# A change to a kernel

A Trainium2 kernel in Tile for eight cores. Each change is traced through the code before it is run; then its result is given, and at the end why.

## The inputs

From the reference program:

~~~python
D_MODEL = 1024
BATCH = 1
SEQ = 1024
DEPTH = 1
GRID_W = 64
CTX_LEN = 256
N_MOD = 6
MLSTM_HEADS = 4
MLSTM_DQK = 128
MLSTM_DV = 256
MLSTM_CHUNK = 64
CONV_K = 5
DIFF_HEADS = 8
DIFF_HEAD_DIM = 64
Q_BLOCK = 128
ROPE_BASE = 10000.0
ROPE_AXIS_DIM = DIFF_HEAD_DIM // 2
ROPE_FREQS = ROPE_AXIS_DIM // 2
FFN_HIDDEN = -(-8 * D_MODEL // (3 * 256)) * 256
M_QK_W = MLSTM_HEADS * MLSTM_DQK
M_V_W = MLSTM_HEADS * MLSTM_DV
M_GATES = 4 * MLSTM_HEADS
DA_W = DIFF_HEADS * 2 * DIFF_HEAD_DIM
IN_SIZES = (M_QK_W, M_QK_W, M_V_W, M_V_W, M_GATES, DA_W, DA_W, DA_W, D_MODEL, D_MODEL)
IN_WIDTH = sum(IN_SIZES)
IN_SPLIT_POINTS = tuple(int(s) for s in np.cumsum(IN_SIZES)[:-1])
kernel_name = 'hybrid_mlstm_diffattn_dit_block'
_drawn_inputs = setup_float32
def setup_float32(seed: int = 0) -> dict:
    key = jax.random.key(0)
    ks = jax.random.split(key, 32)
    def nrm(k, shape, s):
        return jax.random.normal(k, shape, jnp.float32) * s
    fg_base = jnp.linspace(3.0, 6.0, MLSTM_HEADS, dtype=jnp.float32)[None, :]
    b_gate = jnp.concatenate([
        nrm(ks[9], (DEPTH, MLSTM_HEADS), 0.1),
        fg_base + nrm(ks[10], (DEPTH, MLSTM_HEADS), 0.1),
        nrm(ks[11], (DEPTH, MLSTM_HEADS), 0.1),
        fg_base + nrm(ks[12], (DEPTH, MLSTM_HEADS), 0.1)], axis=-1)
    return {
        'x': nrm(ks[0], (BATCH, SEQ, D_MODEL), 1.0),
        'c': nrm(ks[1], (BATCH, D_MODEL), 1.0),
        'ctx': nrm(ks[2], (BATCH, CTX_LEN, D_MODEL), 1.0),
        'c_ctx': nrm(ks[3], (D_MODEL,), 1.0),
        'w_mod': nrm(ks[4], (DEPTH, D_MODEL, N_MOD * D_MODEL), D_MODEL ** -0.5),
        'b_mod': nrm(ks[5], (DEPTH, N_MOD * D_MODEL), 0.02),
        'norm1': 1.0 + nrm(ks[6], (DEPTH, D_MODEL), 0.02),
        'norm2': 1.0 + nrm(ks[7], (DEPTH, D_MODEL), 0.02),
        'w_in': nrm(ks[8], (DEPTH, D_MODEL, IN_WIDTH), D_MODEL ** -0.5),
        'b_gate': b_gate,
        'conv_w': nrm(ks[13], (DEPTH, CONV_K, 2 * M_QK_W), CONV_K ** -0.5),
        'conv_b': nrm(ks[14], (DEPTH, 2 * M_QK_W), 0.02),
        'mlstm_norm': 1.0 + nrm(ks[15], (DEPTH, M_V_W), 0.02),
        'q_norm': 1.0 + nrm(ks[16], (DEPTH, DIFF_HEAD_DIM), 0.02),
        'k_norm': 1.0 + nrm(ks[17], (DEPTH, DIFF_HEAD_DIM), 0.02),
        'lam_vecs': nrm(ks[18], (DEPTH, 4, DIFF_HEAD_DIM), 0.1),
        'diff_norm': 1.0 + nrm(ks[19], (DEPTH, 2 * DIFF_HEAD_DIM), 0.02),
        'w_branch_a': nrm(ks[20], (DEPTH, M_V_W, D_MODEL), M_V_W ** -0.5),
        'w_branch_b': nrm(ks[21], (DEPTH, DA_W, D_MODEL), DA_W ** -0.5),
        'w_out': nrm(ks[22], (DEPTH, D_MODEL, D_MODEL), D_MODEL ** -0.5),
        'w_ffn_in': nrm(ks[23], (DEPTH, D_MODEL, 2 * FFN_HIDDEN), D_MODEL ** -0.5),
        'w_ffn_out': nrm(ks[24], (DEPTH, FFN_HIDDEN, D_MODEL), FFN_HIDDEN ** -0.5),
    }
def setup_float32(seed=0):
    import zlib
    import numpy as np
    out = dict(_drawn_inputs(seed))
    spreads = {}
    factors = {'norm1': 8.0,
     'norm2': 11.518,
     'conv_b': 200.0,
     'mlstm_norm': 94.022,
     'q_norm': 8.0,
     'k_norm': 8.0,
     'diff_norm': 80.003}
    for name, (base, spread) in spreads.items():
        noise = np.random.default_rng([zlib.crc32(name.encode()), seed]).standard_normal(out[name].shape)
        drawn = base * np.exp(spread * noise) if base else spread * noise
        out[name] = jnp.asarray(drawn.astype(out[name].dtype))
    for name, factor in factors.items():
        out[name] = (out[name] * factor).astype(out[name].dtype)
    return out
def setup_inputs():
    return {k: jnp.asarray(v).astype(jnp.bfloat16) for k, v in setup_float32(0).items()}
~~~

## The kernel

This version passes the check below. Parts that the changes do not touch are left out, as marked.

~~~python
import contextlib
import math
import ml_dtypes
import numpy as np
import concourse.bass as bass
from concourse import mybir
BF = mybir.dt.bfloat16
F32 = mybir.dt.float32
F16 = mybir.dt.float16
AF = mybir.ActivationFunctionType
ALU = mybir.AluOpType
AX = mybir.AxisListType
GROUPS = [list(range(8))]
EPS = 1e-6
DBG = None
def input_shard_spec():
    r = ("core_a", "core_b", "hbm")
    return {"c": (None, r), "c_ctx": (r,), "w_mod": (None, r, None)}
def _bf(a):
    return np.ascontiguousarray(np.asarray(a, np.float32).astype(ml_dtypes.bfloat16))
def _consts():
    d = np.arange(128)
# ... lines 23 to 49 left out
def kernel(tc, ins, outs):
    nc = tc.nc
    V, S, T, P, Y = nc.vector, nc.scalar, nc.tensor, nc.gpsimd, nc.sync
    def dump(name, ap):
        if DBG is not None:
            t = nc.dram_tensor("dbg_" + name, list(ap.shape), ap.dtype)
            nc.sync.dma_start(out=t[:], in_=ap)
            DBG.append(name)
# ... lines 58 to 69 left out
    ):
        turn = [0]
        def ps(shape, dt=F32, tag="a", name=None):
            if tag == "a3":
                tag = "aac"[turn[0] % 3]
                turn[0] += 1
            return pp.tile(shape, dt, tag=tag, bufs={"a": 2, "b": 2, "c": 1, "acc": 3}[tag], name=name or tag)
        def w8(pool, n, shape, name):
            return pool.tile(shape, BF, tag="w", bufs=n, name=name)
        cb = cp.tile([128, 1536], BF, name="cb")
        cf = cp.tile([128, 512], F32, name="cf")
        selt = cp.tile([42, 10, 128], BF, name="selt")
# ... lines 82 to 87 left out
        ident16 = cp.tile([128, 128], F16, name="ident16")
        tri = [cf[:, 128:256], cf[:, 256:384]]
        onesf = cf[:, 384:512]
        epsb = cp.tile([128, 6], F32, name="epsb")
        modT = kp.tile([128, 16, 2], F32, name="modT")
        modT2 = kp.tile([128, 32], F32, name="modT2")
        g2bc = kp.tile([128, 1024], F32, name="g2bc")
        vec1 = kp.tile([128, 56], F32, name="vec1")
        vec2 = kp.tile([128, 18], F32, name="vec2")
        vecr1 = kp.tile([56, 128], BF, name="vecr1")
        vecr2 = kp.tile([18, 128], BF, name="vecr2")
        A = kp.tile([128, 16], F32, name="A")
        A2 = kp.tile([128, 8], F32, name="A2")
        lamt = kp.tile([128, 4], F32, name="lamt")
        hcb = kp.tile([128, 1], F32, name="hcb")
        mn8 = kp.tile([128, 1], F32, name="mn8")
        xoT = kp.tile([128, 8, 128], BF, name="xoT")
        gmsg = kp.tile([128, 8, 3, 128], F16, name="gmsg")
        gall = kp.tile([128, 8, 3, 128], F16, name="gall")
        hAmsg = kp.tile([128, 8, 128], BF, name="hAmsg")
        hBmsg = kp.tile([128, 8, 128], BF, name="hBmsg")
        hAall = kp.tile([128, 8, 128], BF, name="hAall")
        hBall = kp.tile([128, 8, 128], BF, name="hBall")
        def exchange(dst, src, name, ns=None, **pat):
            with tc.collective(replica_groups=GROUPS, shared_outs=[dst], sems=1, stream=name) as cc:
                (recv,) = cc.sems
                inc = cc.remote_dma_broadcast_einops(dst, src, remote_sem=recv, **pat)
                kw = {} if ns is None else {"expected_ns": ns}
                cc.wait_inc(recv, inc, acquire=[dst], **kw)
        def after(dma, *srcs):
            for src in srcs:
                tc.add_manual_dep(dma.ins, src.ins.name,
                                  mybir.DependencyInfo(mybir.DependencyClass.Sync, mybir.DependencyReason.DATA),
                                  reason="keep the queues free for the exchange")
            return dma
        def act_set(name):
            return tc.keep_in_program_order(nc.scalar.preload_act_table_set(name))
        A2A = dict(rearrange="R p S f -> S p R f")
        AG = dict(repeat="R p f -> S p R f")
# ... lines 127 to 130 left out
        ):
            qaug = [mp.tile([128, 1024], F16, name="q1aug"), mp.tile([128, 1024], F16, name="q2aug")]
            kaug = [mp.tile([128, 1280], F16, name="k1aug"), mp.tile([128, 1280], F16, name="k2aug")]
            VV = mp.tile([128, 10, 2, 130], BF, name="VV")
            g16 = mp.tile([128, 10, 16], F32, name="g16")
            qT = mp.tile([128, 1024], F16, name="qT")
            kT = mp.tile([128, 1280], F16, name="kT")
            ktok = mp.tile([128, 10, 128], F16, name="ktok")
            chunks = [(0, 512), (512, 512), (1024, 256)]
            with tc.sbuf_pool(name="pa", bufs=1) as pa:
                xnT = pa.tile([128, 8, 1280], F16, name="xnT")
                Wt = pa.tile([128, 6, 8, 128], BF, name="Wt")
                Wv = pa.tile([128, 8, 272], BF, name="Wv")
                wma = pa.tile([128, 2048], BF, tag="wma", bufs=1, name="wma")
                wmb = pa.tile([128, 4096], BF, name="wmb")
                xall = pa.tile([128, 10, 1024], BF, tag="big", bufs=1, name="xall")
                cs = mp.tile([128, 2048], F16, tag="cs", bufs=1, name="cs")
                ct = pa.tile([128, 2], BF, name="ct")
                sc = pa.tile([128, 2], F16, name="sc")
                lamr = mp.tile([128, 256], BF, name="lamr")
                bg = pa.tile([128, 16], BF, name="bg")
                diag = pa.tile([128, 5, 128], F16, name="diag")
# ... lines 153 to 162 left out
                def x_load(t):
                    return Y.dma_start(out=xall[:, t:t + 2, :], in_=xv[:, t:t + 2, :] if t < 8 else cv)
# ... lines 165 to 168 left out
                sg = pa.tile([128, 2], F32, name="sg")
# ... lines 170 to 173 left out
                def mod_part(wm, nj, ni, name):
                    mine = pa.tile([128, nj * ni], F32, name="mine_" + name)
                    gat = mp.tile([128, 8, nj * ni], F32, name="gat_" + name)
                    pm = ps([128, nj * ni], tag="b", name="pm")
                    for j in range(nj):
                        T.matmul(pm[:, j * ni:(j + 1) * ni], wm[:, j * 128:(j + 1) * 128], sc[:, 0:ni],
                                 start=True, stop=True)
                    cpy = V.tensor_copy(mine[:], pm[:])
                    exchange(gat[:], mine[:], "mod_" + name, None, **AG)
                    return gat, cpy
                gat, mine_a = mod_part(wma, 16, 2, "a")
                qkb = pa.tile([128, 2568], F16, tag="wma", bufs=1, name="qkb")
# ... lines 186 to 209 left out
                ssq = pa.tile([128, 10], F32, name="ssq")
                rst = pa.tile([128, 10], F32, name="rst")
# ... lines 212 to 215 left out
                for n_ in (4, 4, 2):
                    dt_ = pa.tile([128, 4, 128], F16, tag="sq", bufs=2, name="dx")
                    dx += [dt_[:, u, :] for u in range(n_)]
                def square(t, eng):
                    if eng is S:
                        junk = pa.tile([128, 1024], BF, tag="junk", bufs=1, name="junk")
                        S.activation(out=junk[:], in_=xt[t], func=AF.Square, accum_out=ssq[:, t:t + 1])
                    else:
                        junk = pa.tile([128, 1024], BF, tag="junk2", bufs=1, name="junk2")
                        eng.scalar_tensor_tensor(junk[:], xt[t], 1.0, xt[t], op0=ALU.mult, op1=ALU.mult, accum_out=ssq[:, t:t + 1])
                def rstd(t0):
                    S.activation(out=rst[:, t0:t0 + 2], in_=ssq[:, t0:t0 + 2], func=AF.Ln, scale=1.0 / 1024, bias=epsb[:, 5:6])
                    S.activation(out=rst[:, t0:t0 + 2], in_=rst[:, t0:t0 + 2], func=AF.Exp, scale=-0.5)
                def diagonal(t0):
                    for t in (t0, t0 + 1):
                        V.tensor_scalar_mul(dx[t], ident16[:], rst[:, t:t + 1])
                pxs = {}
                def px_mm(c0, cn):
                    for k in range(8):
                        px = ps([128, 512], tag=("a3", "acc")[k % 2], name="px")
                        for u in range(cn // 128):
                            t = c0 // 128 + u
                            T.matmul(px[:, u * 128:(u + 1) * 128], xt[t][:, k * 128:(k + 1) * 128], dx[t], start=True, stop=True)
                        pxs[k] = px
                        yield k
                def px_out(c0, cn, k, eng):
                    i = 0 if c0 < 1024 else 1
                    o_ = xnT[:, k, c0:c0 + cn]
                    if eng is S:
                        S.activation(out=o_, in_=pxs[k][:, 0:cn], func=AF.Identity,
                                     scale=A[:, i * 8 + k:i * 8 + k + 1], bias=mv[:, i, k:k + 1])
                    else:
                        V.tensor_scalar(o_, pxs[k][:, 0:cn], A[:, i * 8 + k:i * 8 + k + 1], mv[:, i, k:k + 1],
                                        op0=ALU.mult, op1=ALU.add)
                def transposed(c0, cn, extra):
                    for k in px_mm(c0, cn):
                        px_out(c0, cn, k, (V, S)[k % 2 if k < 6 or cn > 256 else 1])
                        for fn, *args in extra.get(k, ()):
                            fn(*args)
                def vd_tile(t, tag="a3"):
                    p_ = ps([128, 272], tag=tag, name="pvd")
                    for k in range(8):
                        T.matmul(p_[:], xnT[:, k, t * 128:(t + 1) * 128], Wv[:, k, :], start=(k == 0), stop=(k == 7))
                    S.copy(VV[:, t, :, 0:128], p_[:, 0:256].rearrange("p (a b) -> p a b", a=2))
                    S.copy(g16[:, t, :], p_[:, 256:272])
# ... lines 261 to 286 left out
                def w_slice(dst, base):
                    after(Y.dma_start(out=dst, in_=wv_[:, :, bass.ds(pid * 128 + base, 128)]), gate)
# ... lines 289 to 304 left out
                xo = pa.tile([128, 1024], BF, tag="junk2", bufs=1, name="xo")
                after(Y.dma_start(out=xo[:], in_=x_in[bass.ds(pid * 128, 128), :]), gate)
                def proj_fm(sl, c0, cn, name, tag="a3"):
                    p_ = ps([128, 512], tag=tag, name=name)
                    for k in range(8):
                        T.matmul(p_[:, 0:cn], Wt[:, sl, k, :], xnT[:, k, c0:c0 + cn], start=(k == 0), stop=(k == 7))
                    return p_
                roff = [2, 514, 1030]
                def pqk(n):
                    (c0, cn), ro = chunks[n], roff[n]
                    p_ = proj_fm(0, c0, cn, "pqk", "b")
                    S.copy(qkraw[:, ro:ro + cn], p_[:, 0:cn])
# ... lines 317 to 335 left out
                def dq_proj(isk, n):
                    c0, cn = chunks[n]
                    p_ = proj_fm(1 + isk, c0, cn, "pdq", "a3")
                    qg = pa.tile([128, 512], F16, tag="qg", bufs=2, name="qg")
                    if isk:
                        S.activation(out=qg[:, 0:cn], in_=p_[:, 0:cn], func=AF.Identity, scale=vec2[:, 16:17])
                    else:
                        V.tensor_scalar_mul(qg[:, 0:cn], p_[:, 0:cn], vec2[:, 15:16])
                    sq = pa.tile([128, 512], BF, tag="sq", bufs=2, name="sq")
                    S.activation(out=sq[:, 0:cn], in_=p_[:, 0:cn], func=AF.Square)
                    qks[isk, n] = qg, sq
                def dq_rope(isk, n):
# ... lines 348 to 351 left out
                    rq = pa.tile([128, 512], F32, tag="ftmp", bufs=4, name="rq")
# ... lines 353 to 356 left out
                    if c0 < 1024:
                        pr = ps([128, 512], tag="acc", name="pr")
                        T.matmul(pr[:, 0:cn], rot, qg[:, 0:cn], start=True, stop=True)
                        t1 = pa.tile([128, 512], F32, tag="ftmp", bufs=4, name="t1")
                        t2 = pa.tile([128, 512], F32, tag="ftmp", bufs=4, name="t2")
# ... lines 362 to 369 left out
                def xo_mm():
                    po = ps([128, 8, 128], BF, tag="b", name="po")
                    for k in range(8):
                        T.transpose(po[:, k, :], xo[:, k * 128:(k + 1) * 128], ident)
                    S.copy(xoT[:], po[:])
                def mod_rest():
                    box["gat2"] = mod_part(wmb, 32, 1, "b")[0]
                mx = mp.tile([128, 2, 8, 3], F32, name="mx")
                ya = mp.tile([128, 8, 128], F16, name="ya")
                mneg = mp.tile([128, 2, 8], F32, name="mneg")
                mnb = mp.tile([128, 2, 8], BF, name="mnb")
                NB1 = 36
                units = [(4 * g + t, j, hd) for g in range(2) for j in range(3) for t in range(4) for hd in range(2)]
                def max_units(us, tag):
                    for t, j, hd in us:
                        c0, cn = chunks[j]
                        p_ = ps([128, 512], tag=tag, name="pS")
                        T.matmul(p_[:, 0:cn], qaug[hd][:, t * 128:(t + 1) * 128], kaug[hd][:, c0:c0 + cn],
                                 start=True, stop=True)
                        V.tensor_reduce(mx[:, hd, t, j:j + 1], p_[:, 0:cn], axis=AX.X, op=ALU.max)
                def max_done(g):
                    V.tensor_reduce(mneg[:, :, 4 * g:4 * g + 4], mx[:, :, 4 * g:4 * g + 4, :], axis=AX.X, op=ALU.max)
                    V.tensor_scalar_mul(mnb[:, :, 4 * g:4 * g + 4], mneg[:, :, 4 * g:4 * g + 4], -1.0)
                def max_rows(g, tag):
                    for hd in range(2):
                        r = (64, 0)[hd]
                        p_ = ps([128, 512], tag=tag, name="pmx")
                        for u in range(4):
                            T.matmul(p_[r:r + 1, u * 128:(u + 1) * 128], mnb[:, hd, 4 * g + u:4 * g + u + 1], ident,
                                     start=True, stop=True)
                        S.mul(qaug[hd][r:r + 1, g * 512:(g + 1) * 512], p_[r:r + 1, :], 1.0 / 64)
                hh = pid // 2
                def ktok_mm(t):
                    if t % 5 == 0:
                        box["k"] = ps([128, 5, 128], F16, tag="b", name="pk")
                    T.transpose(box["k"][:, t % 5, :], kT[:, t * 128:(t + 1) * 128], ident16[:])
                    if t % 5 == 4:
                        S.copy(ktok[:, t - 4:t + 1, :], box["k"][:])
                def ga_mm(j, c0, k, evac=True):
                    if k == 0:
                        box["g"] = ps([128, 512], tag="a3", name="pga")
                    T.matmul(box["g"][:], Wt[:, 3 + j, k, :], xnT[:, k, c0:c0 + 512], start=(k == 0), stop=(k == 7))
                    if k == 7 and evac:
                        ga_out(j, c0)
                def ga_out(j, c0):
                    gdst = gmsg[:, c0 // 128:c0 // 128 + 4, j, :]
                    S.activation(out=gdst, in_=box["g"][:].rearrange("p (a b) -> p a b", a=4), func=AF.Tanh, scale=0.5)
                    if j == 0:
                        V.tensor_scalar(gdst, gdst, 1.0, mn8[:], op0=ALU.add, op1=ALU.mult)
                def ga_raw(j, c0, ks):
                    for k in ks:
                        ga_mm(j, c0, k, False)
                    if 7 in ks:
                        S.copy(gmsg[:, c0 // 128:c0 // 128 + 4, j, :], box["g"][:].rearrange("p (a b) -> p a b", a=4))
                IG = mp.tile([128, 2, 10], F32, name="IG")
                LF = mp.tile([128, 2, 10], F32, name="LF")
                fx = mp.tile([128, 2, 10], F32, name="fx")
                ab = mp.tile([128, 2, 10], F32, name="ab")
                bcs = mp.tile([128, 2, 10], F32, name="bcs")
                a_ = mp.tile([128, 2, 10], F32, name="a_")
                bL = mp.tile([1, 2, 10], F32, name="bL")
                aT = mp.tile([10, 2, 128], F32, name="aT")
                Gm = [mp.tile([10, 128], F32, name=f"G{d}") for d in range(2)]
                gL = mp.tile([1, 2, 10], F32, name="gL")
                mr = mp.tile([1, 2, 11], F32, name="mr")
                mrow = mp.tile([1, 4, 10], F32, name="mrow")
                bc = mp.tile([128, 4, 10], F32, name="bc")
                pcs = mp.tile([10, 2], F32, name="pcs")
                pcl = mp.tile([10, 2], F32, name="pcl")
                Mrow = [mp.tile([10, 128], F32, name=f"M{d}") for d in range(2)]
                Mhl = [mp.tile([42, 128], BF, name=f"Mhl{d}") for d in range(2)]
# ... lines 441 to 443 left out
                def gsel(g, t0, tn):
                    return gs[:, g, t0:t0 + tn, bass.ds(hh, 1)].rearrange("p t o -> p (t o)")
                def gates_0():
                    V.tensor_tensor(g16[:], g16[:], bg[:].unsqueeze(1).to_broadcast([128, 10, 16]), op=ALU.add)
                    for dst, g0 in ((IG, 0), (fx, 1)):
                        V.tensor_copy(dst[:, 0, 0:2], gsel(g0, 8, 2))
                        V.tensor_copy(dst[:, 0, 2:10], gsel(g0, 0, 8))
                        V.tensor_copy(dst[:, 1, :], gsel(g0 + 2, 0, 10))
                    with tc.issue_after(lnset.ins):
                        S.activation(out=ab[:], in_=fx[:], func=AF.Abs)
                        S.activation(out=ab[:], in_=ab[:], func=AF.Exp, scale=-1.0)
                        S.activation(out=ab[:], in_=ab[:], func=AF.Ln, bias=1.0)
                    V.scalar_tensor_tensor(LF[:], fx[:], 0.0, ab[:], op0=ALU.min, op1=ALU.subtract)
                def gates_1():
                    pb_ = ps([128, 2, 10], tag="b", name="pcs")
                    for d in range(2):
                        T.matmul(pb_[:, d, :], tri[d], LF[:, d, :], start=True, stop=True)
                    V.tensor_copy(bcs[:], pb_[:])
                    V.tensor_sub(a_[:], IG[:], bcs[:])
                    prow = ps([1, 2, 10], tag="b", name="prow")
                    T.matmul(prow[:], onesf[:, 0:1], LF[:], start=True, stop=True)
                    V.tensor_copy(bL[:], prow[:])
                def gates_2():
                    pt_ = ps([10, 2, 128], tag="b", name="paT")
                    for d in range(2):
                        T.transpose(pt_[:, d, :], a_[:, d, :], identf)
                    V.tensor_copy(aT[:], pt_[:])
                    V.tensor_tensor_scan(Gm[0][:], aT[:, 0, :], aT[:, 0, :], -1e30, op0=ALU.max, op1=ALU.max)
                    V.tensor_tensor_scan(Gm[1][:, ::-1], aT[:, 1, ::-1], aT[:, 1, ::-1], -1e30, op0=ALU.max, op1=ALU.max)
# ... lines 473 to 496 left out
                def gates_5():
                    pMt = ps([128, 2, 10], tag="a3", name="pMt")
                    for d in range(2):
                        T.transpose(pMt[:, d, :], Mrow[d][:], identf[0:10, 0:10])
                    V.tensor_copy(Mt[:], pMt[:])
                lsc = math.log(128.0 ** -0.5)
                Mt = mp.tile([128, 2, 10], F32, name="Mt")
                ir = [mp.tile([10, 128], F16, name=f"ir{d}") for d in range(2)]
                emn = mp.tile([128, 2, 10], F32, name="emn")
                wsx = mp.tile([128, 2, 10], F32, name="wsx")
                dec = mp.tile([128, 2, 10], F32, name="dec")
                abias = mp.tile([128, 2, 10], F32, name="abias")
                def gates_6():
                    V.tensor_scalar(pcl[:], pcs[:], lsc, None, op0=ALU.add)
                    for d in range(2):
                        S.activation(out=ir[d][:], in_=Mrow[d][:], func=AF.Exp, scale=-1.0, bias=pcl[:, d:d + 1])
                    V.tensor_add(emn[:], bcs[:], Mt[:])
                    S.activation(out=emn[:], in_=emn[:], func=AF.Exp, scale=-1.0)
                    V.tensor_sub(wsx[:], a_[:], bc[:, 2:4, :])
                    S.activation(out=wsx[:], in_=wsx[:], func=AF.Exp)
                    V.tensor_sub(dec[:], bc[:, 0:2, :], bc[:, 2:4, :])
                    S.activation(out=dec[:], in_=dec[:], func=AF.Exp)
                    V.tensor_scalar(abias[:], a_[:], lsc, None, op0=ALU.add)
                def conv(n):
                    (c0, cn), ro = chunks[n], roff[n]
                    p_ = ps([128, 512], tag="acc", name="pcv")
                    for tap in range(5):
                        T.matmul(p_[:, 0:cn], diag[:, tap, :], qkraw[:, ro + tap - 2:ro + tap - 2 + cn],
                                 start=(tap == 0), stop=(tap == 4))
                    th = pa.tile([128, 512], F32, tag="ftmp", bufs=4, name="th")
                    hu = pa.tile([128, 512], F32, tag="ftmp", bufs=4, name="hu")
                    S.activation(out=th[:, 0:cn], in_=p_[:, 0:cn], func=AF.Tanh, scale=0.5, bias=hcb[:])
                    V.tensor_scalar(hu[:, 0:cn], p_[:, 0:cn], 0.5, hcb[:], op0=ALU.mult, op1=ALU.add)
                    V.scalar_tensor_tensor(qkc[:, c0:c0 + cn], th[:, 0:cn], 1.0, hu[:, 0:cn], op0=ALU.add, op1=ALU.mult)
# ... lines 531 to 535 left out
                qkall = pa.tile([128, 8, 1280], F16, tag="big", bufs=1, name="qkall")
# ... lines 537 to 573 left out
                sdq = mp.tile([128, 4096], BF, tag="cs", bufs=1, name="sdq")
                SD = {(hf, d): sdq[:, (2 * hf + d) * 512:(2 * hf + d + 1) * 512] for hf in range(2) for d in range(2)}
# ... lines 576 to 578 left out
                wvt = mp.tile([128, 9, 2, 129], BF, name="wvt")
                def m_weigh(n_):
                    for d in range(2):
                        s_ = seq[d][n_]
                        P.tensor_scalar_mul(wvt[:, n_, d, :], VV[:, nat[d][s_], 0, 0:129], wsx[:, d, s_:s_ + 1])
                def m_scores(hf):
                    psS = ps([128, 512], tag="b", name="psS")
                    for u in range(4):
                        c = hf * 4 + u
                        T.matmul(psS[:, u * 128:(u + 1) * 128], kT[:, c * 128:(c + 1) * 128], qT[:, c * 128:(c + 1) * 128],
                                 start=True, stop=True)
                    sS = pa.tile([128, 512], F32, tag="ftmp", bufs=4, name="sS")
                    S.copy(sS[:], psS[:])
                    box["sS"] = sS
                def m_decay(hf, d):
                    pD = ps([128, 512], tag="b", name="pD")
                    T.matmul(pD[:], ident, mask4[d], start=True, stop=False)
                    for u in range(4):
                        s_ = nat[d].index(hf * 4 + u)
                        sub = pD[:, u * 128:(u + 1) * 128]
                        T.matmul(sub, selt[:, s_, :], Mhl[d][:], start=False, stop=(u == 3))
                    Dt = pa.tile([128, 512], BF, tag="sq", bufs=2, name="Dt")
                    for u in range(4):
                        s_ = nat[d].index(hf * 4 + u)
                        S.activation(out=Dt[:, u * 128:(u + 1) * 128], in_=pD[:, u * 128:(u + 1) * 128], func=AF.Exp,
                                     bias=abias[:, d, s_:s_ + 1])
                    (V, P)[d].tensor_mul(SD[hf, d], box["sS"][:], Dt[:])
                def m_inter(d, hf):
                    pQ = ps([128, 512], tag="b", name="pQ")
                    for u in range(4):
                        T.matmul(pQ[:, u * 128:(u + 1) * 128], selt[0:10, nat[d].index(hf * 4 + u), :], ir[d][:], start=True, stop=True)
                    V.tensor_mul(qi[d][:, hf * 512:(hf + 1) * 512], pQ[:], qT[:, hf * 512:(hf + 1) * 512])
                todo = []
                def ga_all(j, c0):
                    return [(0.22, ga_mm, (j, c0, k)) for k in range(8)]
                def copies():
                    S.copy(qT[:], qkall[:, bass.ds(hh, 1), 0:1024].rearrange("p o f -> p (o f)"))
                    S.copy(kT[:], qkall[:, bass.ds(hh + 4, 1), :].rearrange("p o f -> p (o f)"))
                todo.append((0.0, ga_out, (1, 0)))
                todo += ga_all(1, 512)[0:4]
                todo.append((0.2, gates_3, ()))
                todo += ga_all(1, 512)[4:8]
                todo.append((0.0, copies, ()))
                todo += ga_all(0, 0)[0:2]
                todo.append((0.2, gates_4, ()))
                todo += ga_all(0, 0)[2:8]
                todo.append((0.2, gates_5, ()))
                todo.append((0.0, gates_6, ()))
                todo += [(0.08, ktok_mm, (t,)) for t in range(10)]
                for t in range(9):
                    todo.append((0.0, m_weigh, (t,)))
                dwork = [(0.3, m_scores, (0,)), (0.8, m_decay, (0, 0)), (0.3, m_inter, (0, 0)), (0.8, m_decay, (0, 1)), (0.3, m_inter, (1, 0)), (0.5, mod_rest, ()),
                         (0.3, m_scores, (1,)), (0.8, m_decay, (1, 0)), (0.3, m_inter, (0, 1)), (0.8, m_decay, (1, 1)), (0.3, m_inter, (1, 1))]
                fill = ga_all(0, 512) + [(0.4, xo_mm, ())] + ga_all(2, 0) + ga_all(2, 512)
                while dwork or fill:
                    todo += dwork[0:1] + fill[0:4]
                    dwork, fill = dwork[1:], fill[4:]
                period = sum(c for c, _, _ in todo) / ((NB1 - 3) // 3)
                sofar, n_ = -0.5, 3
                for cost, fn, args in todo:
                    if fn is gates_3:
                        box["hold"] = True
                    if not box.get("hold") and n_ < NB1 and sofar >= (n_ // 3 - 1) * period:
                        max_units(units[n_:n_ + 3], "acc")
                        n_ += 3
                        if n_ == 27:
                            max_done(0)
                    if n_ >= NB1 - 3 and "rows" not in box:
                        box["rows"] = True
                        max_rows(0, "a3")
                    if fn is ga_mm and args == (2, 512, 7):
                        ga_mm(2, 512, 7)
                        act_set("natural_log_exp_and_others")
                        continue
                    fn(*args)
                    if fn is gates_4:
                        box["hold"] = False
                    sofar += cost
                assert n_ == NB1 and box["rows"]
                late.close()
                region.close()
                gat2 = box["gat2"]
                exchange(gall[:].rearrange("p r j f -> p r (j f)"), gmsg[:].rearrange("p r j f -> p r (j f)"), "gates", 5000, **A2A)
            dump("q1", qaug[0][0:64, :])
            dump("k2", kaug[1][64:128, :])
            dump("VV", VV[:])
            dump("g16", g16[:])
            dump("qT", qT[:])
            dump("gall", gall[:])
            dump("modT2", modT2[:])
            w2 = stack.enter_context(tc.sbuf_pool(name="w2", bufs=1, reuse_waits="tile"))
            wfi = ins["w_ffn_in"][0].rearrange("(k p) c -> p k c", p=128)
            wfo = ins["w_ffn_out"][0].rearrange("(k p) c -> p k c", p=128)
            N1, N2 = 5, 7
            w_ = w8(w2, N2, [128, 4, 1024], "w_out1")
            Y.dma_start(out=w_[:], in_=ins["w_out"][0].rearrange("(k p) c -> p k c", p=128)[:, 4:8, :])
            wab.append(w_)
            wi, wo = [], []
            def load_wi(pool, n, gate=None):
                gI = len(wi)
                wt = w8(pool, n, [128, 2, 8, 256], f"wi{gI}")
                for s_ in range(2):
                    dma = Y.dma_start(out=wt[:, s_], in_=wfi[:, :, s_ * 2816 + gI * 256:s_ * 2816 + gI * 256 + 256])
                    if gate is not None:
                        after(dma, gate)
                wi.append(wt)
            def load_wo(pool, n):
                q = len(wo)
                j, i = q // 3, q % 3
                nk = (8, 8, 6)[i]
                wt = w8(pool, n, [128, 8, 512], f"wo{q}")
                Y.dma_start(out=wt[:, 0:nk], in_=wfo[:, 8 * i:8 * i + nk, j * 512:(j + 1) * 512])
                wo.append(wt)
            for _ in range(4):
                load_wi(w2, N2)
            with tc.sbuf_pool(name="pb", bufs=1, reuse_waits="tile") as pb:
                early = [pb.tile([128, 512], BF, tag="PT", bufs=6, name="PT") for _ in range(6)]
                NUM = pb.tile([128, 8, 2, 129], F32, tag="NUM", bufs=1, name="NUM")
                hb_ = pb.tile([128, 8, 128], BF, tag="hb_", bufs=1, name="hb_")
                def m_state(n_):
                    pk_ = ps([128, 2, 129], tag="b", name="pkv")
                    for d in range(2):
                        T.matmul(pk_[:, d, :], ktok[:, nat[d][seq[d][n_]], :], wvt[:, n_, d, :], start=True, stop=True)
                    Cn = pb.tile([128, 2, 129], F32, tag="C", bufs=2, name="Cn")
                    if n_ == 0:
                        V.tensor_copy(Cn[:], pk_[:])
                    else:
                        for d in range(2):
                            s_ = seq[d][n_]
                            V.scalar_tensor_tensor(Cn[:, d, :], box["C"][:, d, :], dec[:, d, s_:s_ + 1], pk_[:, d, :],
                                                   op0=ALU.mult, op1=ALU.add)
                    box["C"] = Cn
                    Cb = pb.tile([128, 2, 129], BF, tag="Cb", bufs=3, name="Cb")
                    V.tensor_copy(Cb[:], Cn[:])
                    box["Cb", n_] = Cb
                def m_out(n_):
                    m = n_ - 2
                    po_ = ps([128, 2, 129], tag="b", name="pnum")
                    for d in range(2):
                        t = nat[d][seq[d][n_]]
                        T.matmul(po_[:, d, :], SD[t // 4, d][:, (t % 4) * 128:(t % 4 + 1) * 128], VV[:, t, 0, 0:129], start=True, stop=False)
                        T.matmul(po_[:, d, :], qi[d][:, t * 128:(t + 1) * 128], box["Cb", n_ - 1][:, d, :], start=False, stop=True)
                    S.copy(NUM[:, m], po_[:])
                def m_fin(m0):
                    if True:
                        rr = pb.tile([128, 4, 2], F32, tag="rr", bufs=2, name="rr")
                        den = NUM[:, m0:m0 + 4, :, 128]
                        V.scalar_tensor_tensor(rr[:], den, -1.0, den, op0=ALU.mult, op1=ALU.max)
                        V.tensor_max(rr[:, :, 0], rr[:, :, 0], emn[:, 0, 2 + m0:6 + m0])
                        V.tensor_max(rr[:, :, 1], rr[:, :, 1], emn[:, 1, 4 - m0:8 - m0][:, ::-1])
                        V.reciprocal(rr[:], rr[:])
                        for d in range(2):
                            (V, P)[d].tensor_mul(NUM[:, m0:m0 + 4, d, 0:128], NUM[:, m0:m0 + 4, d, 0:128],
                                                 rr[:, :, d].unsqueeze(2).to_broadcast([128, 4, 128]))
                        if m0 == 4:
                            V.tensor_add(hb_[:], NUM[:, :, 0, 0:128], NUM[:, ::-1, 1, 0:128])
                def m_send():
                    ph = ps([128, 8, 128], BF, tag="a", name="ph")
                    for t in range(8):
                        T.transpose(ph[:, t, :], hb_[:, t, :], ident)
                    V.tensor_copy(hAmsg[:], ph[:])
                    exchange(hAall[:], hAmsg[:], "hA", None, **A2A)
                aunits = [(0, kt, hd) for kt in range(10) for hd in range(2)] + [(1, kt, hd) for hd in range(2) for kt in range(10)]
                PTs, accs = {}, {}
                place = [[(0, 0), (0, 1), (0, 2), (1, 0), (1, 1), (1, 2), (2, 0), (2, 1)],
                         [(0, 0), (0, 1), (0, 2), (2, 0), (1, 0), (1, 1), (1, 2), (3, 0)]]
                def a_score(i):
                    g, kt, hd = aunits[i]
                    p_ = ps([128, 512], name="pE")
                    T.matmul(p_[:], kaug[hd][:, kt * 128:(kt + 1) * 128], qaug[hd][:, g * 512:(g + 1) * 512], start=True, stop=True)
                    PT = early.pop(0) if early else pb.tile([128, 512], BF, tag="PT", bufs=6, name="PT")
                    S.activation(out=PT[:], in_=p_[:], func=AF.Exp)
                    PTs[i] = PT
                def a_value(i):
                    g, kt, hd = aunits[i]
                    if g not in accs:
                        accs[g] = [ps([128, 3, 129], tag="bbc"[q] if g else "acc", name=f"acc{q}") for q in range(3)]
                    if g and hd and len(accs[g]) == 3:
                        box["pot", 0] = ps([128, 4, 128], BF, tag="acc", name="pot")
                        accs[g].append(ps([128, 3, 129], tag="acc", name="acc3"))
                    acc = accs[g]
                    for u in range(4):
                        q = hd * 4 + u
                        b_, s_ = place[g][q]
                        T.matmul(acc[b_][:, s_, :], PTs[i][:, u * 128:(u + 1) * 128], VV[:, kt, 1, 0:129],
                                 start=(kt == 0 and s_ == 0), stop=(kt == 9), skip_group_check=True)
                def den(g, q0, q1, rl):
                    q = q0
                    while q < q1:
                        b_, s_ = place[g][q]
                        n_ = sum(1 for p in place[g][q:q1] if p[0] == b_)
                        V.reciprocal(rl[:, q:q + n_], accs[g][b_][:, s_:s_ + n_, 128])
                        q += n_
                def att_first(g):
                    rl = pb.tile([128, 9], F32, tag="rl", bufs=2, name="rl")
                    o_ = pb.tile([128, 4, 128], F32, tag="o_", bufs=1, name="o_")
                    den(g, 0, 4, rl)
                    for u in range(4):
                        b_, s_ = place[g][u]
                        V.tensor_scalar_mul(o_[:, u, :], accs[g][b_][:, s_, 0:128], rl[:, u:u + 1])
                    box["o", g] = o_, rl
                def att_second(g):
                    o_, rl = box["o", g]
                    den(g, 4, 8, rl)
                    V.tensor_scalar_mul(rl[:, 4:8], rl[:, 4:8], lamt[:, 2:3])
                    osq = pb.tile([128, 4, 128], F32, tag="osq", bufs=1, name="osq")
                    oss = pb.tile([128, 4], F32, tag="oss", bufs=2, name="oss")
                    for u in range(4):
                        i = 4 + u
                        b_, s_ = place[g][i]
                        V.scalar_tensor_tensor(o_[:, u, :], accs[g][b_][:, s_, 0:128], rl[:, i:i + 1], o_[:, u, :],
                                               op0=ALU.mult, op1=ALU.add)
                    for u in range(4):
                        if g and u < 3:
                            S.activation(out=osq[:, u, :], in_=o_[:, u, :], func=AF.Square, accum_out=oss[:, u:u + 1])
                        else:
                            V.scalar_tensor_tensor(osq[:, u, :], o_[:, u, :], 1.0, o_[:, u, :], op0=ALU.mult, op1=ALU.mult,
                                                   accum_out=oss[:, u:u + 1])
                    box["oss", g] = oss
                def att_norm(g):
                    o_, oss = box["o", g][0], box["oss", g]
                    S.activation(out=oss[:], in_=oss[:], func=AF.Ln, scale=1.0 / 128, bias=epsb[:, 5:6])
                    S.activation(out=oss[:], in_=oss[:], func=AF.Exp, scale=-0.5)
                    ob = pb.tile([128, 4, 128], BF, tag="ob", bufs=1, name="ob")
                    if g:
                        V.tensor_mul(ob[:, 0:2], o_[:, 0:2], oss[:, 0:2].unsqueeze(2).to_broadcast([128, 2, 128]))
                        for u in (2, 3):
                            S.activation(out=ob[:, u, :], in_=o_[:, u, :], func=AF.Copy, scale=oss[:, u:u + 1])
                    else:
                        V.tensor_mul(ob[:], o_[:], oss[:].unsqueeze(2).to_broadcast([128, 4, 128]))
                    box["ob", g] = ob
                def att_send(g):
                    ob = box["ob", g]
                    pt_ = box["pot", 0] if g == 0 else ps([128, 4, 128], BF, tag="acc", name="pot")
                    for u in range(4):
                        T.transpose(pt_[:, u, :], ob[:, u, :], ident)
                    V.tensor_scalar(hBmsg[:, 4 * g:4 * g + 4, :], pt_[:], vec2[:, 17:18], 1.0 - (0.8 - 0.6 * math.exp(0.0)),
                                    op0=ALU.mult, op1=ALU.mult)
                rounds = [(m_state, (0,)), (m_state, (1,)), (m_state, (2,))]
                for n_ in range(2, 10):
                    rounds.append((m_out, (n_,)))
                    if n_ < 8:
                        rounds.append((m_state, (n_ + 1,)))
                rest = [(max_units, (units[n_:n_ + 2], "b")) for n_ in range(NB1, 48, 2)]
                def mod_done():
                    V.tensor_reduce(modT2[:], gat2[:].rearrange("p r f -> p f r"), axis=AX.X, op=ALU.add)
                    V.tensor_add(modT2[:], modT2[:], vec1[:, 24:56])
                    V.tensor_scalar_mul(modT2[:, 0:8], modT2[:, 0:8], 0.5)
                    V.tensor_scalar(A2[:], modT2[:, 16:24], 1.0, 32.0, op0=ALU.add, op1=ALU.mult)
                    V.tensor_mul(A2[:], A2[:], vec2[:, 0:8])
                hsq = pb.tile([128, 8, 128], BF, name="hsq")
                rsA = pb.tile([128, 4, 128], F32, name="rsA")
                hg = pb.tile([128, 8, 128], F32, tag="NUM", bufs=1, name="hg")
                hAn = pb.tile([128, 8, 128], BF, tag="hb_", bufs=1, name="hAn")
                def ha_square():
                    gate = V.tensor_mul(hsq[:], hAall[:], hAall[:])
                    load_wi(w2, N2, gate)
                    load_wi(w2, N2, gate)
                def ha_sum():
                    pss_ = ps([128, 4, 128], tag="acc", name="pss")
                    for h in range(4):
                        for j in range(2):
                            T.matmul(pss_[:, h, :], onesb, hsq[:, 2 * h + j, :], start=(j == 0), stop=(j == 1))
                    S.activation(out=rsA[:], in_=pss_[:], func=AF.Ln, bias=epsb[:, 1:2])
                    S.activation(out=rsA[:], in_=rsA[:], func=AF.Exp, scale=-0.5)
                def ha_gate():
                    V.tensor_mul(hg[:], hAall[:], gall[:, :, 0, :])
                def ha_scale():
                    for j in range(2):
                        V.tensor_mul(hAn[:].rearrange("p (h j) f -> p h j f", j=2)[:, :, j, :],
                                     hg[:].rearrange("p (h j) f -> p h j f", j=2)[:, :, j, :], rsA[:])
                def fm_half(w_, rhs, name, hf, tag="a", p_=None, us=range(4)):
                    p_ = ps([128, 4, 128], tag=tag, name=name) if p_ is None else p_
                    for u in us:
                        c = hf * 4 + u
                        for k in range(8):
                            T.matmul(p_[:, u, :], w_[k // 4][:, k % 4, c * 128:(c + 1) * 128], rhs[:, k, :],
                                     start=(k == 0), stop=(k == 7))
                    return p_
                def ya_half(hf, u0=0, u1=4):
                    box["ya", hf] = fm_half(wab[0:2], hAn, "pya", hf, "acc", box.get(("ya", hf)), range(u0, u1))
                def ya_out(hf):
                    V.scalar_tensor_tensor(ya[:, 4 * hf:4 * hf + 4, :], gall[:, 4 * hf:4 * hf + 4, 1, :], 1.0, box["ya", hf][:], op0=ALU.add, op1=ALU.mult)
                lp = pb.tile([128, 2, 64], F32, name="lp")
                lv = lamr[:].rearrange("p (a b) -> p a b", b=64)
                def lam_sums():
                    for j in range(2):
                        V.tensor_mul(lp[:, j, :], lv[:, 2 * j, :], lv[:, 2 * j + 1, :])
                    V.tensor_reduce(lamt[:, 0:2], lp[:], axis=AX.X, op=ALU.add)
                def lam_done():
                    S.activation(out=lamt[:, 0:2], in_=lamt[:, 0:2], func=AF.Exp)
                    V.tensor_sub(lamt[:, 2:3], lamt[:, 1:2], lamt[:, 0:1])
                    V.tensor_scalar(lamt[:, 2:3], lamt[:, 2:3], -(0.8 - 0.6 * math.exp(0.0)), None, op0=ALU.add)
                def step_at(table, i):
                    for fn, *args in table.get(i, ()):
                        fn(*args)
                table = {}
                def at(i, fn, *args):
                    table.setdefault(i, []).append((fn, *args))
                for q, u_ in enumerate(units[NB1:]):
                    at(q, max_units, [u_], "c")
                last = len(units) - NB1 - 1
                at(last + 1, max_done, 1)
                at(last + 2, max_rows, 1, "b")
                for q, (fn, args) in enumerate(rounds):
                    at(1 + q, fn, *args)
                    if args == (5,) and fn is m_out:
                        at(4 + q, m_fin, 0)
                at(19, m_fin, 4)
                at(25, m_send)
                at(26, att_second, 0)
                at(33, att_norm, 0)
                at(36, att_send, 0)
                at(36, att_first, 1)
                at(17, lam_sums)
                at(18, lam_done)
                at(28, mod_done)
                at(31, ha_square)
                at(33, ha_sum)
                at(31, ha_gate)
                at(38, ha_scale)
                with tc.manual_schedule(engines={mybir.EngineType.PE, mybir.EngineType.DVE, mybir.EngineType.Activation}):
                    nxt = 0
                    for i in range(40):
                        while nxt < min(40, i + (3 if i < 14 else 4 if i < 16 else 5 if i < 17 else 6)):
                            a_score(nxt)
                            nxt += 1
                        if i != 20:
                            step_at(table, i)
                        a_value(i)
                        if i == 20:
                            step_at(table, i)
                        if i == 19:
                            att_first(0)
                    att_second(1)
                    ya_half(0)
                    att_norm(1)
                    ya_half(1, 0, 2)
                    att_send(1)
                    ya_half(1, 2, 4)
                    ya_out(0)
                    ya_out(1)
                exchange(hBall[:], hBmsg[:], "hB", None, **A2A)
            with tc.sbuf_pool(name="tail", bufs=1, reuse_waits="tile") as tp:
                yT = tp.tile([128, 8, 128], BF, name="yT")
                yb = tp.tile([128, 8, 128], F32, tag="f4", bufs=2, name="yb")
                mark = V.tensor_copy(lamt[:, 3:4], hBall[:, 0, 0:1])
                load_wi(w1, N1, mark)
                load_wi(w1, N1, mark)
                for hf in range(2):
                    p_ = fm_half(wab[2:4], hBall, "pyb", hf)
                    V.scalar_tensor_tensor(yb[:, 4 * hf:4 * hf + 4, :], gall[:, 4 * hf:4 * hf + 4, 2, :], 1.0, p_[:], op0=ALU.add, op1=ALU.mult)
                    V.tensor_add(yT[:, 4 * hf:4 * hf + 4, :], ya[:, 4 * hf:4 * hf + 4, :], yb[:, 4 * hf:4 * hf + 4, :])
                load_wi(w1, N1)
                load_wi(w1, N1)
                x2T = tp.tile([128, 8, 128], F32, name="x2T")
                pz = [ps([128, 2, 128], tag=t_, name="pz") for t_ in "aacb"]
                where = [(c // 2, c % 2) for c in range(8)]
                for kh in range(2):
                    for c, (b_, u) in enumerate(where):
                        for k in range(4 * kh, 4 * kh + 4):
                            T.matmul(pz[b_][:, u, :], wab[4 + kh][:, k % 4, c * 128:(c + 1) * 128], yT[:, k, :],
                                     start=(k == 0 and u == 0), stop=(k == 7), skip_group_check=True)
                for c, (b_, u) in enumerate(where):
                    V.scalar_tensor_tensor(x2T[:, c, :], pz[b_][:, u, :], modT2[:, c:c + 1], xoT[:, c, :], op0=ALU.mult, op1=ALU.add)
                load_wi(w1, N1)
                load_wo(w2, N2)
                dump("x2T", x2T[:])
                x2q = tp.tile([128, 8, 128], BF, tag="sq2", bufs=1, name="x2q")
                for c0, cn in ((0, 4), (4, 2), (6, 2)):
                    S.activation(out=x2q[:, c0:c0 + cn, :], in_=x2T[:, c0:c0 + cn, :], func=AF.Square)
                pr2 = ps([128, 128], tag="b", name="pr2")
                for k in range(8):
                    pr2_mm = T.matmul(pr2[:], onesb, x2q[:, k, :], start=(k == 0), stop=(k == 7))
                def gate_rows():
                    for j in range(2):
                        pg = ps([128, 4, 128], tag="acc", name="pg")
                        for u in range(4):
                            c = 24 + 4 * j + u
                            T.matmul(pg[:, u, :], modT2[:, c:c + 1].to_broadcast([128, 128]), identf, start=True, stop=True)
                        box["pg", j] = pg
                def gate_rows_out():
                    for j in range(2):
                        P_ = box["pg", j][:].rearrange("p a b -> p (a b)")
                        with tc.issue_after(xn_last.ins):
                            V.tensor_copy(g2bc[:, j * 512:(j + 1) * 512], P_)
                with tc.issue_after(pr2_mm.ins):
                    gate_rows()
                rs2 = tp.tile([128, 128], F32, name="rs2")
                S.activation(out=rs2[:], in_=pr2[:], func=AF.Ln, bias=epsb[:, 2:3])
                S.activation(out=rs2[:], in_=rs2[:], func=AF.Exp, scale=-0.5)
                xnn = tp.tile([128, 8, 128], F32, tag="f4", bufs=2, name="xnn")
                xn2 = tp.tile([128, 8, 128], BF, name="xn2")
                for c0, cn in ((0, 2), (2, 3), (5, 3)):
                    V.tensor_mul(xnn[:, c0:c0 + cn, :], x2T[:, c0:c0 + cn, :], rs2[:].unsqueeze(1).to_broadcast([128, cn, 128]))
                for k in range(8):
                    if k < 4:
                        S.activation(out=xn2[:, k, :], in_=xnn[:, k, :], func=AF.Identity, scale=A2[:, k:k + 1], bias=modT2[:, 8 + k:9 + k])
                    else:
                        xn_last = V.tensor_scalar(xn2[:, k, :], xnn[:, k, :], A2[:, k:k + 1], modT2[:, 8 + k:9 + k], op0=ALU.mult, op1=ALU.add)
                gate_rows_out()
                hT = tp.tile([128, 22, 128], BF, name="hT")
                for gI in range(11):
                    pf = ps([128, 2, 2, 128], tag="acc", name="pf")
                    for s_ in range(2):
                        for u in range(2):
                            for k in range(8):
                                T.matmul(pf[:, s_, u, :], wi[gI][:, s_, k, u * 128:(u + 1) * 128], xn2[:, k, :],
                                         start=(k == 0), stop=(k == 7))
                    sa = tp.tile([128, 2, 128], F32, tag="sa", bufs=2, name="sa")
                    S.activation(out=sa[:], in_=pf[:, 0], func=AF.Silu)
                    V.tensor_mul(hT[:, 2 * gI:2 * gI + 2, :], pf[:, 1], sa[:])
                    if gI < 5:
                        load_wo(w2, N2)
                x2k = tp.tile([128, 8, 128], F32, tag="f4", bufs=2, name="x2k")
                for hf in range(2):
                    p_ = ps([128, 4, 128], tag="b", name="px2")
                    for u in range(4):
                        T.transpose(p_[:, u, :], x2T[:, hf * 4 + u, :], identf)
                    with tc.issue_after(xn_last.ins):
                        V.tensor_copy(x2k[:, hf * 4:hf * 4 + 4, :], p_[:])
                held = []
                ov = outs[0][0].rearrange("(r p) f -> p r f", p=128)
                for q, (c0, cn) in enumerate(((0, 256), (256, 256), (512, 256), (768, 256))):
                    j, o0 = c0 // 512, c0 % 512
                    sl = slice(c0, c0 + cn)
                    pout = ps([128, 512], tag="a", name="pout")
                    for k in range(22):
                        T.matmul(pout[:, 0:cn], hT[:, k, :], wo[3 * j + k // 8][:, k % 8, o0:o0 + cn], start=(k == 0), stop=(k == 21))
                    ot = tp.tile([128, 512], F32, tag="ot", bufs=1, name="ot")
                    ob_ = tp.tile([128, cn], BF, name=f"ob_{q}")
                    V.tensor_mul(ot[:, 0:cn], pout[:, 0:cn], g2bc[:, sl])
                    ob_op = V.tensor_add(ob_[:], ot[:, 0:cn], x2k[:].rearrange("p a b -> p (a b)")[:, sl])
                    oall = w8(w1, N1, [128, 8, cn], f"oall{q}")
                    exchange(oall[:], ob_[:], f"out{q}", None, **AG)
                    if held:
                        after(*held.pop(), ob_op)
                    held.append(((Y, S)[q % 2].dma_start(out=ov[:, :, sl], in_=oall[:]),))
~~~

## The check

Each version is built for the chip and then run in the instruction-level simulator with its race detector on. The run must end, and the outputs must be finite and agree with the reference within bounds. A version can fail by a data race, a semaphore race, a deadlock, NaN or inf, wrong values, a read of memory that it has not written, or a refusal by the build. The simulator fills memory that was never written with NaN and refuses most reads of bytes that still belong to an earlier tile. Tile gives a tile its slot at its first write; tiles of one tag take their slots in the order in which the code first writes them, while other ready work may be reordered; a deadlock over slots is found when the kernel is built.

## Change 1, to the kernel above

~~~diff
--- before.py
+++ after.py
@@ -842,7 +842,7 @@
                     S.activation(out=rsA[:], in_=pss_[:], func=AF.Ln, bias=epsb[:, 1:2])
                     S.activation(out=rsA[:], in_=rsA[:], func=AF.Exp, scale=-0.5)
                 def ha_gate():
-                    V.tensor_mul(hg[:], hAall[:], gall[:, :, 0, :])
+                    P.tensor_mul(hg[:], hAall[:], gall[:, :, 0, :])
                 def ha_scale():
                     for j in range(2):
                         V.tensor_mul(hAn[:].rearrange("p (h j) f -> p h j f", j=2)[:, :, j, :],
@@ -889,10 +889,10 @@
                 at(26, att_second, 0)
                 at(33, att_norm, 0)
                 at(36, att_send, 0)
-                at(36, att_first, 1)
+                at(32, att_first, 1)
                 at(17, lam_sums)
                 at(18, lam_done)
-                at(28, mod_done)
+                at(18, mod_done)
                 at(31, ha_square)
                 at(33, ha_sum)
                 at(31, ha_gate)
~~~

### Trace

1. The hunks.
- `ha_gate`: the product `hg = hAall * gall[:, :, 0, :]` moves from `V` to `P`. It touches `hg` (tag "NUM", one buffer), `hAall` and `gall`.
- `at(36, att_first, 1)` becomes `at(32, att_first, 1)`. It touches `rl` (tag "rl", bufs 2), `o_` (tag "o_", bufs 1) and the PSUM tiles of `accs[1]`.
- `at(28, mod_done)` becomes `at(18, mod_done)`. It touches `gat2`, `modT2`, `vec1`, `A2` and `vec2`.

2. `ha_gate` on `P`: are the operands legal? `hg` is F32 [128, 8, 128], `hAall` BF and `gall` F16, all SBUF tiles of the pools `pb` and `kp`. The Trainium skill's PSUM page bars GpSimd from PSUM only, and no operand is there. Shapes are [128, 8, 128] on all three. Legal.

3. Who orders the new `P` access? `hg` takes the slot of `NUM`. `NUM` is last touched in `m_fin(4)` at step 19, by `V.tensor_add(hb_[:], NUM[:, :, 0, 0:128], NUM[:, ::-1, 1, 0:128])`. `P` itself writes `NUM` in `m_fin` (d = 1), before that add. The first write of `hg` is at step 31, so the release is already behind it in the code. `hAall` comes from `exchange(hAall[:], hAmsg[:], "hA", ...)` called at step 25, and `gall` from the "gates" exchange before `pb` opens. The reader is `ha_scale` on `V` at step 38, a tracked tile dependency. `P` is absent from the `manual_schedule` set, so it holds no fixed place against the others. This move closes.

4. `mod_done` at step 18: are its inputs there? `gat2` is received by the exchange inside `mod_part(wmb, 32, 1, "b")`, called through `mod_rest` in `dwork`, before the attention block. `V.tensor_reduce(modT2[:], gat2[:]...)` only waits earlier. `vec1` is an early tile whose writer is left out. `A2` and `modT2` are first read in the tail. Step 18 also runs `lam_done`, on `lamt`, which is disjoint. Every peer sends its part before its own step 18, so the wait closes no cycle. Closed.

5. `att_first(1)` at step 32: are the sums finished? For group 1, `aunits` is hd-major: indices 20 to 29 are hd 0, kt 0 to 9, and 30 to 39 are hd 1. `att_first(1)` reads q 0 to 3, placed by `place[1]` at (0,0), (0,1), (0,2), (2,0). The last matmul for them is `a_value(29)`, traced before step 32. The hd 1 matmuls, running through index 39, go to tiles 1 and 3, so bank tiles 0 and 2 are not being written. The values are complete and no bank is shared.

6. `rl` has bufs 2: group 0 and group 1 each hold one. No wait arises.

7. `o_` has bufs 1: `pb.tile([128, 4, 128], F32, tag="o_", bufs=1, name="o_")`. Is the group 0 tile finished at step 32? Its life runs as follows:
- step 19: `att_first(0)` writes it.
- step 26: `att_second(0)` updates it and squares it.
- step 33: `att_norm(0)` reads it by `V.tensor_mul(ob[:], o_[:], oss[:]...)`.

The last reader is at step 33, one step after the new `att_first(1)`. In the earlier order step 36 came after it.

8. Following that to the engine: the first write of group 1's `o_` is `V.tensor_scalar_mul(o_[:, u, :], accs[1]..., rl[:, u:u + 1])` at step 32, u = 0. It needs the only slot, which is released after all accessors of group 0's tile, the step 33 multiply included. That multiply is also on `V`. The loop lies inside `tc.manual_schedule(engines={PE, DVE, Activation})`, so the DVE stream keeps code order: step 32 before step 33. The write at 32 waits for the read at 33, and the read stands behind the write in the same queue.

9. Could a reorder or another slot open it? DVE is in the manual set, so step 33 cannot be pulled forward. Tag "o_" has no other tile and one buffer. `box["o", 0]` still names the old tile, so `att_norm(0)` truly reads it. The cycle stands on every schedule.

10. Remaining place: "acc" slots. `pot` and `acc3` are made at index 30, `pss` at step 33; `att_first` allocates no PSUM, so that order is unchanged.

11. Weighing: the `P` move and the earlier `mod_done` hold. The single `o_` slot gives a certain cycle on the DVE stream, which the slot allocator meets when the kernel is built, before any value is computed. The forecast is a deadlock.

Verdict before the run: it deadlocks (chance of passing: 3 in 100).

### Result

The version deadlocked.

~~~text
concourse.bass_interp.DeadlockException: Deadlock detected!
Tile o__1781 (needed by I-1784, InstTensorScalarPtr from kernel.py::778) is waiting for a slot of tag 'o_' (without tag= or offset=, a tile's tag is its name) of pool 'pb' (bufs=1); all of that tag's slots are held by o__1632.
Tile wo0_2118 (needed by I-2119, InstDMACopy from kernel.py::690) is waiting for a slot of tag 'w' of pool 'w2' (bufs=7); all of that tag's slots are held by w_out1_1227, wi0_1229, wi1_1232, wi2_1235, wi3_1238, wi4_1765, wi5_1768.
If the tiles on a line above must be live at the same time, raise bufs= for their tag or give some of them another tag.
Core 0, ins I-1785, InstTensorScalarPtr from kernel.py::778 deadlocked waiting for instruction I-1784, InstTensorScalarPtr from kernel.py::778 to start in instruction I-1785
Core 0, ins I-1786, InstTensorScalarPtr from kernel.py::778 deadlocked waiting for instruction I-1784, InstTensorScalarPtr from kernel.py::778 to start in instruction I-1786
Core 0, ins I-1799, InstTensorTensor from kernel.py::808 deadlocked waiting for instruction I-1787, InstTensorScalarPtr from kernel.py::778 to start in instruction I-1799
Core 0, ins I-1827, InstMatmult from kernel.py::814 deadlocked waiting for instruction I-1799, InstTensorTensor from kernel.py::808 to complete in instruction I-1827
Core 0, ins I-1828, InstMatmult from kernel.py::814 deadlocked waiting for instruction I-1799, InstTensorTensor from kernel.py::808 to complete in instruction I-1828
Core 0, ins I-1828, InstMatmult from kernel.py::814 deadlocked waiting for instruction I-1827, InstMatmult from kernel.py::814 to start in instruction I-1828
Core 0, ins I-1829, InstMatmult from kernels/tile_
~~~

## Trying a fix

Steps 7 and 8 found this: `o__1781` is group 1's `o_`, needed by I-1784 at line 778, and `o__1632` is group 0's, kept for `att_norm(0)`. The `wo0_2118` line is downstream; the message is cut. The repair must put that read first, without more SBUF.

~~~diff
--- before.py
+++ after.py
@@ -888,5 +888,5 @@
                 at(25, m_send)
                 at(26, att_second, 0)
-                at(33, att_norm, 0)
+                at(32, att_norm, 0)
                 at(36, att_send, 0)
                 at(32, att_first, 1)
~~~

`att_norm(0)` is registered before `att_first(1)`, so at step 32 the DVE reads group 0's `o_` before group 1's first write asks for the slot. Its `oss` is ready from step 26, and `ob` stays until `att_send(0)` at step 36. No tile or byte is added. The "acc" order is unchanged. The remaining risk is a second fault in the Pool product or the earlier `mod_done`, hidden by the deadlock; neither shows a cycle in the printed code. Chance of passing: 93 in 100.

The patched version passed the check.

The run confirms that putting group 0's last read of `o_` ahead of group 1's first write clears the deadlock; the patched version was not run on a chip. The patch cures the fault and keeps every line of the change. It gives up one step of room before `att_norm(0)`. If more SBUF were allowed and the pool had room, `bufs=2` on `o_`, for 2048 more bytes per partition, would also break the cycle.

## Why change 1 failed

The slot rule stated with the check decides the case, together with the code's `tc.manual_schedule`, which names DVE; no skill page is needed. A tile that takes an occupied slot waits for the earlier tile's last use, and in a queue held in code order that use has to stand in front. Before the change it did: `at(33, att_norm, 0)` came ahead of `at(36, att_first, 1)`.

On a chip. The build stops while the instructions are being ordered, so no program exists and nothing reaches a chip.

The trace in hindsight. The forecast was right, and for the right cause. Steps 7 and 8 decided it, and step 9 rightly ruled out a reorder. Step 5's recount holds: `place[1]` puts q 0 to 3 in tiles 0 and 2, finished by `a_value(29)`. The patched version keeps the `P` product, the early `mod_done` and `att_first(1)` at step 32, so the simulator run accepts them together; no run tested any of them alone, and that settles nothing about the chip. Step 4 rested partly on the writer of `vec1`, which is left out. Its sentence that `A2` and `modT2` are first read in the tail is not exact: `mod_done` itself reads both in place, for example in `V.tensor_add(modT2[:], modT2[:], vec1[:, 24:56])`. Those reads move with the call, so its conclusion stands.

To carry over. When a call is moved inside a manual schedule, check each tile it first writes: a slot of that tag must come free without waiting, directly or through other waits, for anything that stands behind that first write in the fixed order. With one buffer, the slot comes free at the previous tile's last use, be it a read or a write.
